# A change to a kernel

A Trainium2 kernel in Tile. Each change is traced through the code before it is run; then its result is given, and at the end why.

## The inputs

From the reference program:

~~~python
D_MODEL = 1024
BATCH = 1
SEQ = 1024
DEPTH = 1
D_MIX = D_MODEL
D_SSM = D_MIX // 2
D_ATTN = D_MIX // 2
SSM_GROUP_CH = 16
SSM_GROUPS = D_SSM // SSM_GROUP_CH
SSM_STATE = 64
HEAD_DIM = 64
N_HEADS = D_ATTN // HEAD_DIM
KV_HEADS = 2
Q_PER_KV = N_HEADS // KV_HEADS
WINDOW = 128
BLOCK = 128
D_PLE = 256
EPS = 1e-6
SPLIT_SIZES = (D_SSM, D_SSM, N_HEADS * HEAD_DIM, KV_HEADS * HEAD_DIM, KV_HEADS * HEAD_DIM, D_ATTN)
SPLIT_IDX = tuple(int(s) for s in np.cumsum(SPLIT_SIZES)[:-1])
D_IN = sum(SPLIT_SIZES)
kernel_name = "hymba_s5_swa_sink_alibi_layer"
_first_inputs = setup_inputs
_narrow_inputs = setup_inputs
~~~

The reference program's inputs, by name, type and shape:

~~~text
x: float32 [1, 1024, 1024]
p: float32 [1, 1, 1024, 256]
pre_norm_g: float32 [1, 1024]
w_in: float32 [1, 1024, 2304]
ssm_lam_re: float32 [1, 32, 64]
ssm_lam_im: float32 [1, 32, 64]
ssm_log_step: float32 [1, 32]
ssm_b_re: float32 [1, 32, 64, 16]
ssm_b_im: float32 [1, 32, 64, 16]
ssm_c_re: float32 [1, 32, 16, 64]
ssm_c_im: float32 [1, 32, 16, 64]
ssm_d: float32 [1, 512]
ssm_w_glu: float32 [1, 512, 512]
ssm_b_glu: float32 [1, 512]
attn_sinks: float32 [1, 8]
w_out: float32 [1, 1024, 1024]
post_norm_g: float32 [1, 1024]
pl_w_proj: float32 [1, 256, 1024]
pl_w_gate: float32 [1, 1024, 1024]
pl_b_gate: float32 [1, 1024]
~~~

## The kernel

This version passes the check below. Parts that the changes do not touch are left out, as marked.

~~~python
import math
from contextlib import ExitStack
from functools import partial
import numpy as np
import concourse.bass as bass
import concourse.tile as tile
from concourse import mybir
from concourse.masks import make_identity
F32 = mybir.dt.float32
F32R = mybir.dt.float32r
I32 = mybir.dt.int32
AF = mybir.ActivationFunctionType
ALU = mybir.AluOpType
AX = mybir.AxisListType
PSUM = bass.MemoryType.PSUM
DRAM = bass.MemoryType.DRAM
P = 128
D = 1024
T = 1024
KT = D // P
HALF = 512
G = 32
N = 64
PC = 16
CH = 8
NC = T // CH
EPS = 1e-6
HEADS = 8
NB = T // P
AHEAD = 20
BUFS = dict(t4=4, w_st=2, w_hi=4, w_lo=4, ta=2, mt=1, m=1, w=2, sw=2, qt=2, tz=2, co=2, si=2, u=2, e0=2, e1=1,
            coef=2, t7=2, stat=12, ps_mm=4, ps_tab=2, ps_w=1, ps_y=1)
MAGIC = 1.5 * 2.0**23
TWO_PI = 2.0 * math.pi
def _split_const(value, bits):
    m, e = math.frexp(value)
    return math.ldexp(math.floor(math.ldexp(m, bits)), e - bits)
PI_1 = _split_const(TWO_PI, 9)
PI_2 = _split_const(TWO_PI - PI_1, 11)
PI_3 = TWO_PI - PI_1 - PI_2
LN2_1 = _split_const(math.log(2.0), 11)
LN2_2 = math.log(2.0) - LN2_1
def layer_kernel(
    tc, x_in, xT, xS, pT, w_in, w_glu, w_out, w_gate, w_proj, vecs, sinks,
    lam_re, lam_im, log_step, bc, ssm_d, out,
):
    nc = tc.nc
    V, S, Q, PE = nc.vector, nc.scalar, nc.gpsimd, nc.tensor
    with ExitStack() as top:
        cp = top.enter_context(tc.tile_pool(name="const", bufs=1))
        mp = top.enter_context(tc.tile_pool(name="main", bufs=1))
        pp = top.enter_context(tc.tile_pool(name="psum", bufs=4, space=PSUM))
        dp = top.enter_context(tc.tile_pool(name="scratch", bufs=1, space=DRAM))
        w_in012 = [mp.tile([P, KT, P], F32, name="w_in012", tag="t4", bufs=BUFS["t4"]) for _ in range(3)]
        vec = cp.tile([P, 28], F32, name="vec")
        nc.scalar.dma_start(out=vec, in_=vecs)
        for i in range(3):
            nc.scalar.dma_start(out=w_in012[i][:, 0], in_=w_in[i][:, 0])
        ident = cp.tile([P, P], F32, name="ident")
        make_identity(nc, ident)
        g_pre, g_post = vec[:, 0:8], vec[:, 8:16]
        hb_gate = cp.tile([P, 8], F32, name="hb_gate")
        hb_glu = cp.tile([P, 4], F32, name="hb_glu")
        def t16(shape, dt, name):
            return mp.tile(shape, dt, name=name, tag="t16", bufs=7)
        def t4(shape, dt, name):
            return mp.tile(shape, dt, name=name, tag="t4", bufs=BUFS["t4"])
        def t2(shape, dt, name, tag):
            return mp.tile(shape, dt, name=name, tag=tag, bufs=BUFS[tag])
        def bank(tag, shape=(P, 512)):
            return pp.tile(list(shape), F32, name="ps_" + tag, tag=tag, bufs=BUFS["ps_" + tag])
        def split_to(hi, lo, t):
            S.activation(hi, t, AF.Copy)
            V.tensor_tensor(out=lo, in0=t, in1=hi.bitcast(F32), op=ALU.subtract)
        def load_part(hi, lo, src, ks, st=None):
            if st is None:
                st = t2([P, ks.stop - ks.start, P], F32, "w_st", "w_st")
            i = nc.sync.dma_start(out=st, in_=src[:, ks])
            split_to(hi, lo, st)
            return i
        w_last = []
        def load_split(src, kt):
            w = []
            for k in range(0, kt, 4):
                n = min(4, kt - k)
                hi = t2([P, n, P], F32R, "w_hi", "w_hi")
                lo = t2([P, n, P], F32R, "w_lo", "w_lo")
                w_last[:] = [load_part(hi, lo, src, slice(k, k + n))]
                w.append((hi, lo))
            return w
        def products(ps, w, act, ks, first=True, last=True):
            ah, al = act
            for n, (kw, ka) in enumerate(ks):
                wh, wl = (t[:, kw % 4, :] for t in w[kw // 4])
                f, l = first and n == 0, last and n == len(ks) - 1
                for h, o in enumerate(ps):
                    yield PE.matmul(o, lhsT=wh, rhs=ah(ka, h), start=f, stop=False)
                for h, o in enumerate(ps):
                    yield PE.matmul(o, lhsT=wh, rhs=al(ka, h), start=False, stop=False)
                for h, o in enumerate(ps):
                    yield PE.matmul(o, lhsT=wl, rhs=ah(ka, h), start=False, stop=l)
        def product(*args, **kw):
            for _ in products(*args, **kw):
                pass
        def by_half(tiles, n=4):
            return lambda k, h: tiles[k // n][:, k % n, h * HALF : (h + 1) * HALF]
        def over_partitions(sumsq, others):
            ps = bank("w")
            for t in range(8):
                PE.matmul(ps[:, t : t + 1], lhsT=sumsq[:, t * P : (t + 1) * P],
                          rhs=ones_col, start=True, stop=True)
                next(others, None)
            return ps[:, 0:8]
        def row_rstd(sums, name, between):
            v = cp.tile([P, 8], F32, name=name + "v")
            V.tensor_scalar(out=v, in0=sums, scalar1=1.0 / D, scalar2=EPS, op0=ALU.mult, op1=ALU.add)
            r = cp.tile([P, 8], F32, name=name + "r")
            V.tensor_scalar(out=r.bitcast(I32), in0=v.bitcast(I32), scalar1=-0.5, scalar2=float(0x5F3759DF), op0=ALU.mult, op1=ALU.add)
            V.tensor_scalar(out=v, in0=v, scalar1=-0.5, scalar2=None, op0=ALU.mult)
            e = cp.tile([P, 8], F32, name=name + "e")
            for _ in range(3):
                V.tensor_tensor(out=e, in0=r, in1=r, op=ALU.mult)
                V.tensor_tensor(out=e, in0=e, in1=v, op=ALU.mult)
                last = V.scalar_tensor_tensor(out=r, in0=e, scalar=1.5, in1=r, op0=ALU.add, op1=ALU.mult)
            if between:
                between(last)
            rb = t4([P, T], F32, name + "b")
            for h in range(2):
                pb = bank("yw"[h])
                for t in range(4):
                    PE.transpose(pb[:, t * P : (t + 1) * P],
                                 r[:, 4 * h + t : 4 * h + t + 1].broadcast_to([P, P]), ident)
                S.copy(out=rb[:, h * HALF : (h + 1) * HALF], in_=pb)
            return rb
        ones_col = cp.tile([P, 1], F32, name="ones_col")
        V.memset(ones_col, 1.0)
        S.activation(cp.tile([P, 1], F32, name="first"), ones_col, AF.Copy)
# ... lines 138 to 144 left out
        sums = cp.tile([P, 8], F32, name="sums")
        def place(k):
            return (x_st if k < 4 else x_sq)[:, k % 4, :]
        def load_x(k, t=slice(0, T)):
            st, hi, lo = place(k)[:, t], x_hi[k // 4][:, k % 4, t], x_lo[k // 4][:, k % 4, t]
            i = nc.sync.dma_start(out=st, in_=xT[k * P : (k + 1) * P, t])
            S.activation(hi, st, AF.Copy, scale=g_pre[:, k : k + 1])
            V.scalar_tensor_tensor(out=lo, in0=st, scalar=g_pre[:, k : k + 1],
                                   in1=hi.bitcast(F32), op0=ALU.mult, op1=ALU.subtract)
            return i
        def square_x(t):
            sq = place(t)
            i = nc.sync.dma_start(out=sq, in_=x_in[t * P : (t + 1) * P, :])
            S.activation(sq, sq, AF.Square, accum_out=sums[:, t : t + 1])
            return i
        u_dr = [dp.tile([P, CH, NC], F32, name=f"u_dr{c}") for c in range(4)]
        y_dr = [dp.tile([P, CH, NC], F32, name=f"y_dr{c}") for c in range(4)]
        z_dr = [dp.tile([P, CH, NC], F32, name=f"z_dr{c}") for c in range(4)]
        def by_step(t):
            return t.rearrange("p (c j) -> p c j", j=CH)
        def evac_u(c, ps):
            u_sb = t4([P, CH, NC], F32, "u_sb")
            for h, o in enumerate(ps):
                V.tensor_tensor(
                    out=u_sb[:, :, h * 64 : (h + 1) * 64].rearrange("p j c -> p c j"),
                    in0=by_step(o), in1=by_step(rstd[:, h * HALF : (h + 1) * HALF]), op=ALU.mult)
            nc.sync.dma_start(out=u_dr[c], in_=u_sb)
        def psum_pair(tag="mm"):
            return [bank(tag) for _ in range(2)]
        warm = bank("y")
        for _ in range(21):
            PE.transpose(warm[:, 0:P], ident, ident)
        w012 = []
        for i in range(2):
            w012.append([(t2([P, 4, P], F32R, "w_hi", "w_hi"), t2([P, 4, P], F32R, "w_lo", "w_lo")) for _ in range(2)])
        w2 = t16([P, 2, KT, P], F32R, "w_2")
        w012.append([(w2[:, 0, 4 * i : 4 * i + 4], w2[:, 1, 4 * i : 4 * i + 4]) for i in range(2)])
        ps012 = [psum_pair(), psum_pair(), psum_pair("tab")]
        def load_w(i, a, b):
            hi, lo = (t[:, a % 4 : a % 4 + b - a] for t in w012[i][a // 4])
            st = w_in012[i][:, a:b]
            if a:
                nc.sync.dma_start(out=st, in_=w_in[i][:, a:b])
            split_to(hi, lo, st)
        with tc.manual_schedule(engines={mybir.EngineType.Activation, mybir.EngineType.DVE}):
            load_x(0, slice(0, HALF))
            load_w(0, 0, 1)
# ... lines 192 to 204 left out
        def first_tiles(lo, hi):
            for h in range(2 if lo == 0 else 0):
                for i in range(3):
                    product([ps012[i][h]], w012[i], tuple(lambda k, _, f=f: f(k, h) for f in xact), [(0, 0)], last=False)
            for k in range(max(lo, 1), hi):
                for i in range(3):
                    product(ps012[i], w012[i], xact, [(k, k)], first=k == 0, last=k == KT - 1)
        chain, u_first = [], []
        with tc.manual_schedule(engines={mybir.EngineType.PE}):
            first_tiles(0, 4)
        def fourth_tile(ins):
            chain.append(ins)
            first_tiles(4, KT)
            with tc.high_priority():
                for ps in ps012:
                    u_sb = t4([P, CH, NC], F32, "u_sb")
                    for h, o in enumerate(ps):
                        S.copy(out=u_sb[:, :, h * 64 : (h + 1) * 64].rearrange("p j c -> p c j"), in_=by_step(o))
                    u_first.append(u_sb)
            w3.extend(load_split(w_in[3], KT))
            ps3.extend(psum_pair())
            product(ps3, w3, xact, [(k, k) for k in range(5)], last=False)
        w3, ps3 = [], []
        with tc.manual_schedule(engines={mybir.EngineType.PE}):
            with tc.high_priority():
                rstd = row_rstd(sums, "pre", fourth_tile)
            product(ps3, w3, xact, [(k, k) for k in range(5, KT)], first=False)
        with tc.high_priority():
            for c, u_sb in enumerate(u_first):
                V.tensor_tensor(out=u_sb, in0=u_sb, in1=rstd.rearrange("p (c j) -> p j c", j=CH), op=ALU.mult)
                nc.sync.dma_start(out=u_dr[c], in_=u_sb)
        def project(m):
            w = load_split(w_in[m], KT)
            ps = psum_pair()
            product(ps, w, xact, [(k, k) for k in range(KT)])
            return ps
        carved, carved_n = [], list(range(4))
        def small(shape, name):
            n = math.prod(shape[1:])
            if not carved or carved[1] + n > 512:
                carved[:] = [t2([P, 512], F32, "setup", ("co", "co", "si", "si")[carved_n.pop(0)]), 0]
            t = carved[0][:, carved[1] : carved[1] + n]
            carved[1] += n
            return t if len(shape) == 2 else t.rearrange("p (a b) -> p a b", b=shape[2])
        def kept(shape, name):
            return cp.tile(shape, F32, name=name)
        sgn = cp.tile([P, 1], F32, name="sgn")
# ... lines 252 to 257 left out
        for h in range(2):
            r = slice(64 * h, 64 * h + 64)
            nc.sync.dma_start(out=lam[r, 0, :], in_=lam_re)
            nc.sync.dma_start(out=lam[r, 1, :], in_=lam_im)
        nc.sync.dma_start(out=lst, in_=log_step.broadcast_to([P, G]))
        ddt = cp.tile([P, G], F32, name="ddt")
        nc.sync.dma_start(out=ddt, in_=ssm_d)
        setup_loads.close()
        def ts(o, i, s1, s2=None, op0=ALU.mult, op1=ALU.add):
            if s2 is None:
                V.tensor_scalar(out=o, in0=i, scalar1=s1, scalar2=None, op0=op0)
            else:
                V.tensor_scalar(out=o, in0=i, scalar1=s1, scalar2=s2, op0=op0, op1=op1)
        def tt(o, a, b, op):
            V.tensor_tensor(out=o, in0=a, in1=b, op=op)
        def stt(o, a, s, b, op0, op1):
            V.scalar_tensor_tensor(out=o, in0=a, scalar=s, in1=b, op0=op0, op1=op1)
        def exp_exact(x, n, name, minus_one=None):
# ... lines 276 to 293 left out
            return e
        step = exp_exact(lst, G, "st")
        ab = small([P, 2, G], "ab")
        tt(ab, lam, step.unsqueeze(1).broadcast_to([P, 2, G]), ALU.mult)
# ... lines 298 to 304 left out
        NA = 8
# ... lines 306 to 351 left out
        def cmul(o_re, o_im, a_re, a_im, b_re_, b_im_, shape, name):
            n = math.prod(shape[1:])
            def temp(tag):
                return t2([P, n], F32, name, tag).rearrange("p (a b) -> p a b", b=shape[2])
            t1, t2_, t3, t4_ = (temp(t) for t in ("qt", "qt", "w", "w"))
            tt(t1, a_re, b_re_, ALU.mult)
            tt(t2_, a_im, b_im_, ALU.mult)
            tt(t3, a_re, b_im_, ALU.mult)
            tt(t4_, a_im, b_re_, ALU.mult)
            tt(o_re, t1, t2_, ALU.subtract)
            tt(o_im, t3, t4_, ALU.add)
        def powers(lo, n, by):
            def b(t):
                return t[:, by : by + 1, :].broadcast_to([P, n, G])
            cmul(L_re[:, by + lo : by + lo + n, :], L_im[:, by + lo : by + lo + n, :],
                 L_re[:, lo : lo + n, :], L_im[:, lo : lo + n, :], b(L_re), b(L_im), [P, n, G], f"L{by}")
# ... lines 368 to 397 left out
        GB = 4
        WID = GB * NC
        def big(name, tag):
            return t2([P, WID], F32, name, tag)
        t7_dr = dp.tile([G // GB, GB, PC, 2 * CH, PC], F32, name="t7_dr")
# ... lines 403 to 407 left out
        last = cp.tile([P, PC], F32, name="last")
# ... lines 409 to 411 left out
        def of_in(L, c):
            return L[:, c * GB : c * GB + GB, :].unsqueeze(2).broadcast_to([P, GB, PC, CH])
        def of_out(L, c):
            return L[:, 1 : 1 + CH, c * GB : c * GB + GB].rearrange("p k g -> p g k").unsqueeze(3).broadcast_to([P, GB, CH, PC])
        def view_in(t):
            return t.rearrange("p (g q k) -> p g q k", k=CH, q=PC)
        def view_out(t):
            return t.rearrange("p (g k q) -> p g k q", k=CH, q=PC)
        def ev(t):
            return t.rearrange("p (g a b) -> p g a b", a=8, b=16)
        def per_in(b, n):
            return b["coef"][:, :, n, :].unsqueeze(3).broadcast_to([P, GB, PC, CH])
        def per_out(b, n):
            return b["coef"][:, :, n, :].unsqueeze(2).broadcast_to([P, GB, CH, PC])
        def inputs(b):
            c = b["c"]
            gs = slice(c * GB, (c + 1) * GB)
            U = b["U"] = t2([P, GB, NC], F32, "U", "u")
            nc.sync.dma_start(out=U, in_=u_dr[c // 2][(c % 2) * 64 : (c % 2) * 64 + 64].rearrange("(g q) j c -> (q j) g c", q=PC))
            coef = b["coef"] = t2([P, GB, 4, PC], F32, "coef", "coef")
            with tc.issue_after(loaded.ins):
                nc.sync.dma_start(out=coef, in_=bc[:, gs])
            t1, mt = big("t1", "ta"), big("mt", "mt")
            b["mt"] = mt
# ... lines 436 to 440 left out
            for g in range(GB):
                PE.transpose(ps[:, g * P : (g + 1) * P], mt[:, g * P : (g + 1) * P], ident)
            S.copy(out=m, in_=ps)
        def into_states(b):
# ... lines 445 to 448 left out
            for g in range(GB):
                PE.matmul(ps[:, g * NC : (g + 1) * NC], lhsT=m[:, g * P : (g + 1) * P], rhs=U[:, g, :],
                          start=True, stop=True)
            S.copy(out=w, in_=ps)
            b["w2"] = swapped(w, nc.scalar)
            ps = bank("tab")
            for g in range(GB):
                PE.matmul(ps[:, g * PC : (g + 1) * PC], lhsT=mt[:, g * P : (g + 1) * P],
                          rhs=coef[:, g, 2, :], start=True, stop=True)
            t7 = b["t7"] = t2([P, GB, PC], F32, "t7", "t7")
            tt(t7, last.unsqueeze(1).broadcast_to([P, GB, PC]),
               ddt[:, gs].unsqueeze(2).broadcast_to([P, GB, PC]), ALU.mult)
# ... lines 461 to 463 left out
            for g in range(GB):
                nc.sync.dma_start(out=bass.AP(tensor=t7_dr.tensor, offset=o + g * PC * n + n - PC, ap=[[n, PC], [-PC, CH], [1, PC]]), in_=t7[:, g, :])
            for g in range(GB):
                nc.sync.dma_start(out=tz[:, g * P : (g + 1) * P],
                                  in_=bass.AP(tensor=t7_dr.tensor, offset=o + g * PC * n + CH * PC, ap=[[n, PC], [-PC, CH], [1, P]]))
            a, qt = big("t2", "ta"), big("qt", "qt")
            tt(view_out(a), of_out(L_re, c), per_out(b, 2), ALU.mult)
            tt(view_out(qt), of_out(L_im, c), per_out(b, 3), ALU.mult)
# ... lines 472 to 476 left out
            def a_(t):
                return t[:, gs, :].unsqueeze(3).broadcast_to([P, GB, 8, 16])
            def b_(t):
                return t[:, gs, :].unsqueeze(2).broadcast_to([P, GB, 8, 16])
# ... lines 481 to 488 left out
        swaps = []
        def swapped(src, queue):
            dst = big("sw", "sw")
            queue.dma_start(out=dst[0:64], in_=src[64:128])
            swaps.append(queue.dma_start(out=dst[64:128], in_=src[0:64]))
            return dst
        def scan(b):
            w, w2, co, si, c = (b[n] for n in ("w", "w2", "co", "si", "c"))
            tt(w, w, co, ALU.mult)
            tt(w2, w2, si, ALU.mult)
            tt(w, w, w2, ALU.add)
            s = b["s"] = big("s", "w")
            for g in range(GB):
                V.tensor_tensor_scan(out=s[:, g * NC : (g + 1) * NC],
                                     data0=r8[:, c * GB + g : c * GB + g + 1].broadcast_to([P, NC]),
                                     data1=w[:, g * NC : (g + 1) * NC], initial=0.0, op0=ALU.mult, op1=ALU.add)
            b["s2"] = swapped(s, nc.sync)
        def outputs(b, behind):
            s, s2, co, si, c, U, tz, qt = (b[n] for n in ("s", "s2", "co", "si", "c", "U", "tz", "qt"))
            with ExitStack() as after:
                for i in behind:
                    after.enter_context(tc.issue_after(i.ins))
                tt(s, s, co, ALU.mult)
                tt(s2, s2, si, ALU.mult)
            tt(s, s, s2, ALU.subtract)
            y = t2([P, GB, NC], F32, "y", "sw")
            ps = bank("y")
            for g in range(GB):
                PE.matmul(ps[:, g * NC : (g + 1) * NC], lhsT=tz[:, g * P : (g + 1) * P], rhs=U[:, g, :],
                          start=True, stop=False)
                PE.matmul(ps[:, g * NC + 1 : (g + 1) * NC], lhsT=qt[:, g * P : (g + 1) * P],
                          rhs=s[:, g * NC : (g + 1) * NC - 1], start=False, stop=True)
            b["gelu"] = S.activation(y, ps.rearrange("p (g c) -> p g c", c=NC), AF.Gelu_apprx_tanh)
            for g in range(GB):
                r = (c % 2) * 64 + g * PC
                b["stored"] = nc.sync.dma_start(out=y_dr[c // 2][r : r + PC].rearrange("q i c -> i q c"), in_=y[:, g, :])
        def scaled(ps, t, scale=1.0):
            for h, o in enumerate(ps):
                hs = slice(h * HALF, (h + 1) * HALF)
                V.scalar_tensor_tensor(out=t[:, hs], in0=o, scalar=scale, in1=rstd[:, hs], op0=ALU.mult, op1=ALU.mult)
            return t
        def project_k():
            t = scaled(project(8), t4([P, T], F32, "k_f"))
            for kv in range(2):
                rows = slice(64 * kv, 64 * kv + 64)
                split_to(kk_hi[rows, kv, :], kk_lo[rows, kv, :], t[rows])
        def copy_k(kv, part):
            rows, other = slice(64 * kv, 64 * kv + 64), slice(64 - 64 * kv, 128 - 64 * kv)
            nc.sync.dma_start(out=part[other, kv, :].bitcast(F32), in_=part[rows, kv, :].bitcast(F32))
        def project_v():
            vt = scaled(project(9), t4([P, T], F32, "v_f"))
            for half in range(2):
                ps = bank("tab")
                for b in range(4):
                    PE.transpose(ps[:, b * P : (b + 1) * P], vt[:, (4 * half + b) * P : (4 * half + b + 1) * P], ident)
                S.copy(out=v_f[:, half * HALF : (half + 1) * HALF], in_=ps)
            V.tensor_tensor(out=v_step[:, P:T], in0=v_f[:, P:T], in1=v_f[:, 0 : T - P], op=ALU.subtract)
        def project_q(m):
            ps = project(14 + m)
            for h, o in enumerate(ps):
                hs = slice(h * HALF, (h + 1) * HALF)
                V.tensor_tensor(out=q_f[:, m, hs], in0=o, in1=rstd[:, hs], op=ALU.mult)
        def project_z_attn(m):
            t = scaled(project(10 + m), t4([P, T], F32, "z_half"), 0.5)
            z = z_att[:, m, :]
            S.activation(z, t, AF.Tanh)
            V.scalar_tensor_tensor(out=z, in0=z, scalar=1.0, in1=t, op0=ALU.add, op1=ALU.mult)
        def project_z_ssm(m):
            t = t4([P, CH, NC], F32, "z_half")
            for h, o in enumerate(project(4 + m)):
                hs = slice(h * HALF, (h + 1) * HALF)
                V.scalar_tensor_tensor(out=t[:, :, h * 64 : (h + 1) * 64].rearrange("p i c -> p c i"),
                                       in0=o.rearrange("p (c i) -> p c i", i=CH), scalar=0.5,
                                       in1=rstd[:, hs].rearrange("p (c i) -> p c i", i=CH), op0=ALU.mult, op1=ALU.mult)
            z = t4([P, CH, NC], F32, "z_tanh")
            S.activation(z, t, AF.Tanh)
            V.scalar_tensor_tensor(out=z, in0=z, scalar=1.0, in1=t, op0=ALU.add, op1=ALU.mult)
            nc.sync.dma_start(out=z_dr[m], in_=z)
        kk = t16([P, 2, 2, T], F32R, "kk")
        kk_hi, kk_lo = kk[:, 0], kk[:, 1]
        v_f = cp.tile([P, T], F32, name="v_f")
        v_step = cp.tile([P, T], F32, name="v_step")
# ... lines 571 to 574 left out
        k_copies = [partial(copy_k, kv, part) for kv in range(2) for part in (kk_hi, kk_lo)]
        with tc.high_priority(offset=AHEAD):
            inputs(batch[0])
            into_states(batch[0])
            phases(batch[0])
        project_k()
        tiles = ([project_v] + [partial(project_q, m) for m in range(4)] + [partial(project_z_attn, m) for m in range(4)]
                 + [partial(project_z_ssm, m) for m in range(2)])
        for c, b in enumerate(batch):
            with tc.high_priority(offset=AHEAD):
                following = batch[c + 1] if c + 1 < len(batch) else None
                if following:
# ... lines 587 to 592 left out
            for f in tiles[len(tiles) * c // len(batch) : len(tiles) * (c + 1) // len(batch)]:
                f()
                if k_copies and c > 1:
                    with tc.issue_after(w_last[0].ins):
                        k_copies.pop()()
        own = cp.tile([P, P], I32, name="own")
        Q.memset(own, 1)
        Q.affine_select(out=own, in_=own, compare_op=ALU.is_ge, fill=0, base=0, pattern=[[-1, P]], channel_multiplier=1)
        dist, near = (t2([P, P], F32, n, "coef") for n in ("dist", "near"))
        Q.iota(dist, pattern=[[-1, P]], base=P, channel_multiplier=1, allow_small_or_imprecise_dtypes=True)
        Q.iota(near, pattern=[[-1, P]], base=0, channel_multiplier=1, allow_small_or_imprecise_dtypes=True)
        V.copy_predicated(out=dist, mask=own, data=near)
        bias = [t2([P, 4, P], F32, "bias", "e0") for _ in range(2)]
        for h in range(HEADS):
            V.tensor_scalar(out=bias[h // 4][:, h % 4, :], in0=dist, scalar1=-8.0 * 2.0 ** (-(h + 1)), scalar2=None, op0=ALU.mult)
        sink = cp.tile([P, HEADS], F32, name="sink")
        nc.sync.dma_start(out=sink, in_=sinks.broadcast_to([P, HEADS]))
        V.tensor_scalar(out=sink, in0=sink, scalar1=-1.0, scalar2=None, op0=ALU.mult)
        own_t = cp.tile([P, P], F32, name="own_t")
        Q.memset(own_t, 1.0)
        Q.affine_select(out=own_t, in_=own_t, compare_op=ALU.is_ge, fill=0.0, base=0, pattern=[[1, P]], channel_multiplier=-1)
        def queries(b):
            qs = slice(b * P, (b + 1) * P)
            hi = t2([P, 4, P], F32R, "bq_hi", ("mt", "tz")[b % 2])
            lo = t2([P, 4, P], F32R, "bq_lo", ("m", "sw")[b % 2])
            split_to(hi, lo, q_f[:, :, qs])
            st = [t2([P, 4, P], F32R, "bq", t) for t in ("u", "si")]
            for kv in range(2):
                rows, other = slice(64 * kv, 64 * kv + 64), slice(64 - 64 * kv, 128 - 64 * kv)
                nc.gpsimd.dma_start(out=st[kv][rows].bitcast(F32), in_=hi[rows].bitcast(F32))
                nc.gpsimd.dma_start(out=st[kv][other].bitcast(F32), in_=lo[rows].bitcast(F32))
            return st
        def stat(name):
            return t2([P, 4], F32, name, "stat")
        class Unit:
            def __init__(self, i):
                self.b, self.half = divmod(i, 2)
                self.qs = slice(self.b * P, (self.b + 1) * P)
                self.ms = slice(2 * self.half, 2 * self.half + 2)
            def scores(self):
                b = self.b
                k0 = max(b - 1, 0) * P
                wk = b * P + P - k0
                self.sc = t2([P, 4, P + 1], F32, "sc", ("w", "co")[self.half])
                Q.tensor_copy(out=self.sc.rearrange("p (a b) s -> p a b s", a=2)[:, :, :, P],
                              in_=sink.rearrange("p (a b) -> p a b", a=2)[:, :, self.ms])
                self.ps = [bank("tab", (P, 2, 2 * P)) for _ in range(2)]
                for kv, ps in enumerate(self.ps):
                    for i in range(2):
                        o, l = ps[:, i, 0:wk], bq[b][kv][:, 2 * self.half + i, :]
                        PE.matmul(o, lhsT=l, rhs=kk_hi[:, kv, k0 : k0 + wk], start=True, stop=False)
                        PE.matmul(o, lhsT=l, rhs=kk_lo[:, kv, k0 : k0 + wk], start=False, stop=True)
                    if b == 0:
                        S.copy(out=self.sc[:, 2 * kv : 2 * kv + 2, 0:P], in_=ps[:, :, 0:P])
# ... lines 647 to 660 left out
                                           scalar=sink[:, h : h + 1], op0=ALU.add, op1=ALU.min, accum_out=mx[:, m : m + 1])
            def exponents(self):
                self.sm = stat("sm")
                for m in range(4):
                    S.activation(self.sc[:, m, :], self.sc[:, m, :], AF.Exp, bias=self.mx[:, m : m + 1], scale=-1.0,
                                 accum_out=self.sm[:, m : m + 1])
            def normalized(self):
                sc, sm = self.sc, self.sm
                V.reciprocal(out=sm, in_=sm)
                for m in range(4):
                    if self.half:
                        S.activation(sc[:, m, 0:P], sc[:, m, 0:P], AF.Copy, scale=sm[:, m : m + 1])
                    else:
                        V.tensor_scalar(out=sc[:, m, 0:P], in0=sc[:, m, 0:P], scalar1=sm[:, m : m + 1], scalar2=None, op0=ALU.mult)
            def transposed(self):
                pt = self.pt = bank("wy"[self.half])
                for m in range(4):
                    PE.transpose(pt[:, m * P : (m + 1) * P], self.sc[:, m, 0:P], ident)
                self.p = t2([P, 4, P], F32, "p", "ta")
                self.moved = S.copy(out=self.p, in_=pt.rearrange("p (m q) -> p m q", m=4))
            def parted(self):
                if self.b:
                    self.own = t2([P, 4, P], F32, "p_own", "qt")
                    V.tensor_tensor(out=self.own, in0=self.pt.rearrange("p (m q) -> p m q", m=4),
                                    in1=own_t.unsqueeze(1).broadcast_to([P, 4, P]), op=ALU.mult)
            def values(self):
                pv = self.pv = bank("wy"[self.half], (P, 2, P))
                parts = [(v_f, self.b - 1, self.p), (v_step, self.b, self.own)] if self.b else [(v_f, 0, self.p)]
                for n, (v, kb, p) in enumerate(parts):
                    for kv in range(2):
                        cols = slice(kb * P + 64 * kv, kb * P + 64 * kv + 64)
                        PE.matmul(pv[64 * kv : 64 * kv + 64], lhsT=v[:, cols], rhs=p[:, 2 * kv : 2 * kv + 2, :],
                                  start=n == 0, stop=n == len(parts) - 1)
            def gated(self):
                V.tensor_tensor(out=q_f[:, self.ms, self.qs], in0=self.pv, in1=z_att[:, self.ms, self.qs], op=ALU.mult)
        HC = CH // 2
        pieces = {}
        def at(n, f, *args):
            pieces.setdefault(n, []).append(partial(f, *args))
        ssm_end = batch[-1]
        def behind(i):
            return tc.issue_after(i.ins) if i else ExitStack()
        class SsmGate:
            def __init__(self, m, n):
                self.m = m
                at(n - 3, self.load)
                for k in range(KT):
                    at(n + k, self.multiply, k)
                for i, f in enumerate((self.scale, self.tanh, self.store)):
                    at(n + KT + i, f)
            def load(self):
                self.w = load_split(w_in[4 + self.m], KT)
            def multiply(self, k):
                if k == 0:
                    self.ps = psum_pair()
                product(self.ps, self.w, xact, [(k, k)], first=k == 0, last=k == KT - 1)
            def scale(self):
                t = self.t = t4([P, CH, NC], F32, "z_half")
                for h, o in enumerate(self.ps):
                    hs = slice(h * HALF, (h + 1) * HALF)
                    V.scalar_tensor_tensor(out=t[:, :, h * 64 : (h + 1) * 64].rearrange("p i c -> p c i"),
                                           in0=o.rearrange("p (c i) -> p c i", i=CH), scalar=0.5,
                                           in1=rstd[:, hs].rearrange("p (c i) -> p c i", i=CH), op0=ALU.mult, op1=ALU.mult)
            def tanh(self):
                self.z = t4([P, CH, NC], F32, "z_tanh")
                with behind(self.m == 3 and ssm_end["gelu"]):
                    S.activation(self.z, self.t, AF.Tanh)
            def store(self):
                V.scalar_tensor_tensor(out=self.z, in0=self.z, scalar=1.0, in1=self.t, op0=ALU.add, op1=ALU.mult)
                with behind(self.m == 3 and ssm_end["stored"]):
                    nc.sync.dma_start(out=z_dr[self.m], in_=self.z)
        class Glu:
            def __init__(self, hf, m, n):
                self.hf, self.m = hf, m
                at(n - 3, self.load)
                for k in range(2):
                    at(n + k, self.multiply, k)
                for i, f in enumerate((self.tanh, self.gate, self.split)):
                    at(n + 2 + i, f)
            def load(self):
                self.w = t2([P, 4, P], F32, "w_glu", "w_hi")
                with behind((self.hf, self.m) > (0, 1) and glu_in["last"]):
                    nc.sync.dma_start(out=self.w, in_=w_glu[self.m])
                self.zt = t4([P, 2, HALF], F32, "z_th")
                with behind(glu_in["last"]):
                    nc.sync.dma_start(out=self.zt[:, 0].rearrange("p (i c) -> p i c", i=HC), in_=z_dr[self.m][:, HC * self.hf : HC * self.hf + HC, :])
            def multiply(self, n):
                if n == 0:
                    self.ps = bank("mm")
                for k in (2 * n, 2 * n + 1):
                    PE.matmul(self.ps, lhsT=self.w[:, k, :], rhs=glu_in["y"][:, self.hf, k, :], start=k == 0, stop=k == 3)
            def tanh(self):
                S.activation(self.zt[:, 1], self.ps, AF.Tanh, bias=hb_glu[:, self.m : self.m + 1], scale=0.5)
            def gate(self):
                z, th = self.zt[:, 0], self.zt[:, 1]
                V.scalar_tensor_tensor(out=th, in0=th, scalar=1.0, in1=glu_in["y"][:, self.hf, self.m, :], op0=ALU.add, op1=ALU.mult)
                V.scalar_tensor_tensor(out=th, in0=th, scalar=0.5, in1=z, op0=ALU.mult, op1=ALU.mult)
            def split(self):
                hs = slice(self.hf * HALF, (self.hf + 1) * HALF)
                split_to(glu_out[0][:, self.m, hs], glu_out[1][:, self.m, hs], self.zt[:, 1])
        glu_in, glu_out = {}, []
        def load_y():
            y = glu_in["y"] = t16([P, 2, 4, HALF], F32, "y_all")
            for c, hf in [(c, hf) for c in range(4) for hf in range(2)]:
                with behind(swaps[-1]):
                    glu_in["last"] = nc.sync.dma_start(out=y[:, hf, c, :].rearrange("p (i c) -> p i c", i=HC), in_=y_dr[c][:, HC * hf : HC * hf + HC, :])
        n = 0
        for m in range(2, 4):
            SsmGate(m, n)
            n += KT
        at(n - 4, load_y)
        for hf in range(2):
            if hf == 0:
                at(n, lambda: glu_out.extend(t16([P, 4, T], F32R, f"m_{i}") for i in ("hi", "lo")))
            for m in range(4):
                Glu(hf, m, n)
                n += 2
        mixed = [None] * 2
        class OutHalf:
            def __init__(self, m, ns):
                self.m = m
                at(ns[0] - 3, self.load)
                for k, n in enumerate(ns):
                    at(n, self.multiply, k)
                at(ns[-1] + 1, self.store)
            def load(self):
                self.w = load_split(w_out[self.m][:, 0:4], 4)
            def multiply(self, k):
                if k == 0:
                    self.ps = psum_pair()
                product(self.ps, self.w, (by_half([glu_out[0]]), by_half([glu_out[1]])), [(k, k)], first=k == 0, last=k == 3)
            def store(self):
                if self.m % 4 == 0:
                    mixed[self.m // 4] = t16([P, 4, T], F32, "mixed")
                for h, o in enumerate(self.ps):
                    S.copy(out=mixed[self.m // 4][:, self.m % 4, h * HALF : (h + 1) * HALF], in_=o)
        for m in range(KT):
            OutHalf(m, [n, n + 1, n + 2, n + 6 + m] if m < 2 else range(n, n + 4))
            n += (3, 5)[m] if m < 2 else 4
        def run_pieces(lo, hi):
            for n in range(lo, hi):
                for f in pieces.get(n, ()):
                    f()
        units = [Unit(i) for i in range(2 * NB)]
        steps = ((Unit.gated, 14, 10), (Unit.values, 13, 9), (Unit.transposed, 7, 7), (Unit.parted, 7, 7), (Unit.normalized, 5, 5),
                 (Unit.exponents, 3, 3), (Unit.maxima, 1, 1), (Unit.scores, 0, 0))
        n, ahead, end = min(pieces), 1, max(pieces) + 1
        with tc.manual_schedule(engines={mybir.EngineType.PE}):
            bq = {0: queries(0)}
            run_pieces(n, ahead)
            n = ahead
            for t in range(4 * len(units) + steps[0][2]):
                for step, half, i in [(s, h, (t - lags[h]) // 4) for s, *lags in steps for h in range(2) if (t - lags[h]) % 4 == 0]:
                    if 0 <= i < len(units) and i % 2 == half:
                        with tc.high_priority(offset=AHEAD), behind(ssm_end["gelu"]):
                            step(units[i])
                if t % 8 == 1 and t // 8 + 1 < NB:
                    bq[t // 8 + 1] = queries(t // 8 + 1)
                if t % 8 != 5:
                    run_pieces(n, n + 1)
                    n += 1
            run_pieces(n, end)
        pls = []
        FIRST = 3
        def per_layer(m):
            if m < FIRST:
                w = load_split(w_proj[m], 2)
            else:
                w = [tuple(wp[:, n, m - FIRST] for n in range(2))]
            ps = psum_pair("tab" if m % 3 == 1 else "mm")
            yield from products(ps, w, (by_half([pt[:, 0]]), by_half([pt[:, 1]])), [(0, 0), (1, 1)])
            for o in ps:
                t = t2([P, HALF], F32, "pls", ("si", "u", "e0", "co", "tz", "qt", "w", "sw")[m])
                S.copy(out=t, in_=o)
                pls.append(t)
        pt = t16([P, 2, 2, T], F32R, "pt")
        for k in range(2):
            t = t4([P, T], F32, "p_st")
            nc.sync.dma_start(out=t, in_=pT[k * P : (k + 1) * P, :])
            split_to(pt[:, 0, k, :], pt[:, 1, k, :], t)
        for m in range(FIRST):
            for _ in per_layer(m):
                pass
        last_unit = ExitStack()
        last_unit.enter_context(tc.issue_after(units[-1].moved.ins))
        a_hi = t16([P, 4, T], F32R, "a_hi")
        a_lo = t16([P, 4, T], F32R, "a_lo")
        for b in range(NB):
            qs = slice(b * P, (b + 1) * P)
            split_to(a_hi[:, :, qs], a_lo[:, :, qs], q_f[:, :, qs])
        wp = t16([P, 2, KT - FIRST, 2, P], F32R, "wp")
        for a, b in ((FIRST, 6), (6, KT)):
            st = t4([P, b - a, 2, P], F32, "wp_st")
            nc.sync.dma_start(out=st, in_=w_proj[a:b].rearrange("m p k n -> p m k n"))
            split_to(wp[:, 0, a - FIRST : b - FIRST], wp[:, 1, a - FIRST : b - FIRST], st)
        last_unit.close()
        sumsq = t4([P, T], F32, "sumsq2")
        aact = (by_half([a_hi]), by_half([a_lo]))
        for m in range(KT):
            w = load_split(w_out[m][:, 4:KT], 4)
            ps = psum_pair("tab" if m % 3 == 1 else "mm")
            product(ps, w, aact, [(k, k) for k in range(4)])
# ... lines 863 to 865 left out
                def half(t):
                    return t.rearrange("p (j c) -> p j c", j=CH)[:, :, 64 * h : 64 * h + 64]
# ... lines 868 to 876 left out
        for i in range(2):
            load_part(*w2[i], w_gate[2], slice(4 * i, 4 * i + 4))
        w_first = [load_split(w_gate[m], KT) for m in range(2)] + [w2]
        h_hi, h_lo = zip(*[[t16([P, 4, T], F32R, f"h_{n}{i}") for n in ("hi", "lo")] for i in range(2)])
        hact = (by_half(h_hi), by_half(h_lo))
        lows = []
        def make_h(k):
            x2 = t4([P, T], F32, "x2")
            nc.sync.dma_start(out=x2, in_=xS[k * P : (k + 1) * P, :])
            for t in [slice(0, HALF), slice(HALF, T)] if k == 0 else [slice(0, T)]:
                hk = mixed[k // 4][:, k % 4, t]
                with ExitStack() as after:
                    if k:
                        after.enter_context(tc.issue_after((sums2 if k == 1 else lows[k - 2]).ins))
# ... lines 891 to 894 left out
                low = V.tensor_tensor(out=lo, in0=hk, in1=hi.bitcast(F32), op=ALU.subtract)
            lows.append(low)
            return sum2
        def finish(m, o, h, a=0, n=HALF):
            hs = slice(h * HALF + a, h * HALF + a + n)
            t = t2([P, HALF], F32, "o_t", "ta")[:, 0:n]
            S.activation(t, o, AF.Tanh, bias=hb_gate[:, m : m + 1], scale=0.5)
            V.scalar_tensor_tensor(out=t, in0=t, scalar=1.0, in1=pls[2 * m + h][:, a : a + n], op0=ALU.add, op1=ALU.mult)
            V.scalar_tensor_tensor(out=t, in0=t, scalar=0.5, in1=mixed[m // 4][:, m % 4, hs], op0=ALU.mult, op1=ALU.add)
            nc.sync.dma_start(out=out[m * P : (m + 1) * P, hs], in_=t)
        with tc.manual_schedule(engines={mybir.EngineType.PE}):
            others = (s for m in range(FIRST, KT) for s in per_layer(m))
            def some(n):
                for _ in range(n):
                    next(others)
            some(12)
            with tc.high_priority():
                rstd2 = row_rstd(over_partitions(sumsq, others), "post", lambda _: some(8))
            for _ in others:
                pass
            with tc.high_priority(offset=2 * AHEAD):
                sums2 = make_h(0)
                make_h(1)
            ps_first = [psum_pair("tab" if m == 2 else "mm") for m in range(3)]
            for k in range(KT):
                if k > 1:
                    with tc.high_priority(offset=2 * AHEAD):
                        make_h(k)
                for i in range(3):
# ... lines 924 to 927 left out
        for m in range(3, KT):
            w = load_split(w_gate[m], KT)
            ps = psum_pair("tab" if m % 3 == 2 else "mm")
            if m < KT - 1:
# ... lines 932 to 935 left out
            for h, a, n in ((0, 0, HALF), (1, 0, HALF // 2), (1, HALF // 2, HALF // 2)):
                o = ps[h] if a == 0 else bank("tab")
                piece = tuple(lambda k, _, f=f: f(k, h)[:, a : a + n] for f in hact)
                with tc.manual_schedule(engines={mybir.EngineType.PE}):
                    product([o[:, 0:n]], w, piece, [(k, k) for k in range(KT)])
                finish(m, o[:, 0:n], h, a, n)
def _blocks(w, kt):
    k, m = w.shape
    return np.ascontiguousarray(w.reshape(kt, P, m // P, P).transpose(2, 1, 0, 3))
def _pairs(a, axis):
    a = np.moveaxis(a, axis, 0)
    a = a.reshape((2, 4, 64) + a.shape[1:]).swapaxes(0, 1).reshape(a.shape)
    return np.moveaxis(a, 0, axis)
def kernel(x, p, pre_norm_g, w_in, ssm_lam_re, ssm_lam_im, ssm_log_step, ssm_b_re, ssm_b_im,
           ssm_c_re, ssm_c_im, ssm_d, ssm_w_glu, ssm_b_glu, attn_sinks, w_out, post_norm_g,
           pl_w_proj, pl_w_gate, pl_b_gate):
    import concourse.bacc as bacc
    from concourse.bass_utils import run_bass_kernel_spmd as run
    def c(a):
        return np.ascontiguousarray(a)
    x, p, w_in = np.asarray(x), np.asarray(p), np.asarray(w_in)[0]
    u, zs, q, k, v, za = np.split(w_in, [512, 1024, 1536, 1664, 1792], axis=1)
    w_in = np.concatenate([u, zs, k, v, _pairs(za, 1), _pairs(q, 1)], axis=1)
    wo = np.asarray(w_out)[0]
    wo = np.concatenate([wo[:512], _pairs(wo[512:], 0)], axis=0)
    def steps(a):
        return c(a.reshape(-1, NC, CH).transpose(0, 2, 1).reshape(-1, T))
    def cols(a):
        return np.asarray(a)[0].reshape(-1, P).T
    b_re, b_im = (np.asarray(a)[0].transpose(1, 0, 2) for a in (ssm_b_re, ssm_b_im))
    c_re, c_im = (np.asarray(a)[0].transpose(2, 0, 1) for a in (ssm_c_re, ssm_c_im))
    ins = {
        "x": c(x[0]), "xT": c(x[0].T), "xS": steps(x[0].T), "pT": steps(p[0, 0].T),
        "w_in": _blocks(w_in, 8), "w_glu": _blocks(np.asarray(ssm_w_glu)[0], 4),
        "w_out": _blocks(wo, 8), "w_gate": _blocks(np.asarray(pl_w_gate)[0], 8),
        "w_proj": _blocks(np.asarray(pl_w_proj)[0], 2),
        "vecs": c(np.concatenate([cols(pre_norm_g), cols(post_norm_g), cols(pl_b_gate), cols(ssm_b_glu)], axis=1)),
# ... lines 973 to 979 left out
    args = [nc.dram_tensor("in_" + n, a.shape, mybir.dt.from_np(a.dtype), kind="ExternalInput").ap() for n, a in ins.items()]
    out = nc.dram_tensor("out_T", (D, T), F32, kind="ExternalOutput").ap()
    with tile.TileContext(nc, schedule_with_timeline_sim=True) as tc:
        layer_kernel(tc, *args, out)
    r = run(nc, [{"in_" + n: a for n, a in ins.items()}], core_ids=[0])
    return c(r.results[0]["out_T"].reshape(D, CH, NC).transpose(2, 1, 0)).reshape(1, T, D)
~~~

## The check

Each version is built for the chip and then run in the instruction-level simulator with its race detector on. The run must end, and the outputs must be finite and agree with the reference within bounds. A version can fail by a data race, a semaphore race, a deadlock, NaN or inf, wrong values, a read of memory that it has not written, or a refusal by the build. The simulator fills memory that was never written with NaN and refuses most reads of bytes that still belong to an earlier tile. Tile gives a tile its slot at its first write; tiles of one tag take their slots in the order in which the code first writes them, while other ready work may be reordered; a deadlock over slots is found when the kernel is built.

## Change 1, to the kernel above

~~~diff
--- before.py
+++ after.py
@@ -78,6 +78,18 @@
             i = nc.sync.dma_start(out=st, in_=src[:, ks])
             split_to(hi, lo, st)
             return i
+        def load_blocks(src, kt):
+            st = []
+            for k in range(0, kt, 4):
+                st.append(t2([P, 4, P], F32, "w_st", "w_st"))
+                nc.sync.dma_start(out=st[-1], in_=src[:, k : k + 4])
+            return st
+        def split_blocks(st):
+            w = []
+            for t in st:
+                w.append(tuple(t2([P, 4, P], F32R, n, n) for n in ("w_hi", "w_lo")))
+                split_to(*w[-1], t)
+            return w
         w_last = []
         def load_split(src, kt):
             w = []
@@ -703,13 +715,16 @@
         class SsmGate:
             def __init__(self, m, n):
                 self.m = m
-                at(n - 3, self.load)
+                at(n - 5, self.load)
+                at(n - 2, self.halves)
                 for k in range(KT):
                     at(n + k, self.multiply, k)
                 for i, f in enumerate((self.scale, self.tanh, self.store)):
                     at(n + KT + i, f)
             def load(self):
-                self.w = load_split(w_in[4 + self.m], KT)
+                self.w = load_blocks(w_in[4 + self.m], KT)
+            def halves(self):
+                self.w = split_blocks(self.w)
             def multiply(self, k):
                 if k == 0:
                     self.ps = psum_pair()
@@ -732,7 +747,7 @@
         class Glu:
             def __init__(self, hf, m, n):
                 self.hf, self.m = hf, m
-                at(n - 3, self.load)
+                at(n - 4, self.load)
                 for k in range(2):
                     at(n + k, self.multiply, k)
                 for i, f in enumerate((self.tanh, self.gate, self.split)):
@@ -779,12 +794,15 @@
         class OutHalf:
             def __init__(self, m, ns):
                 self.m = m
-                at(ns[0] - 3, self.load)
+                at(ns[0] - 5, self.load)
+                at(ns[0] - 2, self.halves)
                 for k, n in enumerate(ns):
                     at(n, self.multiply, k)
                 at(ns[-1] + 1, self.store)
             def load(self):
-                self.w = load_split(w_out[self.m][:, 0:4], 4)
+                self.w = load_blocks(w_out[self.m][:, 0:4], 4)
+            def halves(self):
+                self.w = split_blocks(self.w)
             def multiply(self, k):
                 if k == 0:
                     self.ps = psum_pair()
@@ -802,10 +820,10 @@
                 for f in pieces.get(n, ()):
                     f()
         units = [Unit(i) for i in range(2 * NB)]
-        steps = ((Unit.gated, 14, 10), (Unit.values, 13, 9), (Unit.transposed, 7, 7), (Unit.parted, 7, 7), (Unit.normalized, 5, 5),
+        steps = ((Unit.gated, 14, 10), (Unit.values, 13, 9), (Unit.transposed, 7, 7), (Unit.parted, 8, 8), (Unit.normalized, 5, 5),
                  (Unit.exponents, 3, 3), (Unit.maxima, 1, 1), (Unit.scores, 0, 0))
         n, ahead, end = min(pieces), 1, max(pieces) + 1
-        with tc.manual_schedule(engines={mybir.EngineType.PE}):
+        with tc.manual_schedule(engines={mybir.EngineType.PE, mybir.EngineType.DVE, mybir.EngineType.Activation}):
             bq = {0: queries(0)}
             run_pieces(n, ahead)
             n = ahead
~~~

### Trace

1. The diff, hunk by hunk.
   - `load_blocks` / `split_blocks` are new: DMAs into `w_st` (2 slots), then ACT and DVE splits into `w_hi` / `w_lo` (4 slots each).
   - `SsmGate`: load moves from n-3 to n-5, the splits go to n-2.
   - `Glu.load` moves from n-3 to n-4. It touches tag `w_hi` (`w_glu`) and tag `t4` (`z_th`).
   - `OutHalf`: load at ns[0]-5, splits at ns[0]-2.
   - `Unit.parted` goes from lag 7 to lag 8. It touches tag `qt` and PSUM tags `w` / `y`.
   - `manual_schedule` around the unit/piece loop now also covers DVE and Activation, so those two queues follow the written order.

2. Piece numbers. `n = 0`; `SsmGate(2, 0)` and `SsmGate(3, 8)` leave n = 16. `load_y` is at 12. The eight `Glu` objects have n = 16, 18, ..., 30, and n ends at 32. `OutHalf` 0 uses 32, 33, 34, 38; `OutHalf` 1 uses 35, 36, 37, 42; `OutHalf` 2 uses 40 to 43; the later ones step by 4, up to 60 to 63 for m = 7.

3. Shapes and names of the new helpers. `load_blocks(w_in[4 + self.m], KT)` takes k = 0 and 4, each [P, 4, P], and the `OutHalf` source has 4 blocks, so k = 0 only. `split_blocks` returns (hi, lo) pairs, which `products` unpacks from `w[kw // 4]`. `self.w` is replaced by `halves` at n-2, before `multiply` at n. The bytes are written before they are read.

4. Can `w_st` run out? Gate 2 loads two tiles at -5 and splits them at -2. Gate 3 loads at 3 and splits at 6. `OutHalf` 0 loads at 27 and splits at 30; `OutHalf` 1 loads at 30, after `halves` of 0 in the list, and splits at 33. For m = 7 the load is at 55 and the split at 58. At most two tiles are live, which is the slot count.

5. Can `w_hi` run out under fixed order? Gate 2 holds two until pieces 3 and 7; gate 3 takes two at 6, which fills all four at most. Gate 3's are last read at 11 and 15. `Glu` j takes one at 12+2j and reads it last at 17+2j, so three are live at once; at 12 and 14 these sit on gate 2's two freed slots, at 16 on a slot freed at 11. At piece 30, `OutHalf` 0 joins the last `Glu` only. At 38, `OutHalf` 0 multiplies its last k before `halves` of 2 in the list. Never above four.

6. `parted` at lag 8. For even unit i: transposed at t = 4i+7, parted at 4i+8, values at 4i+13, gated at 4i+14, next `w` use at 4i+15. For odd i: 4i+7, 4i+8, 4i+9, 4i+10. `values` allocates a new `w` or `y` bank and writes it only after `parted` has been traced, so the old `pt` has all its readers in front. `p_own` in `qt`: units i and i+1 (i even) write at 4i+8 and 4i+12, and both are read at 4i+13. Two slots suffice.

7. `queries`. `queries(b+1)` comes at t = 8b+1; its `u` and `si` tiles need those of b-1, whose last `scores` is at 8b-4. That comes earlier on PE. This place holds.

8. Now tag `t4`, with `t4=4`. Its users in the loop are `z_half` (scale), `z_tanh` (tanh) and `z_th` (`Glu.load`). One more tile is live: `rb = t4([P, T], F32, name + "b")` is returned as `rstd`, and `SsmGate.scale` still reads `rstd[:, hs]`. Gate 2 runs at 8, 9, 10: `rstd`, `z_half`, `z_tanh` make three, and two of them are freed after `store` at 10.

9. Do the earlier `Glu` loads fit with gate 3? Gate 3 has scale at 16, tanh at 17, store at 18. `Glu` 0 has load at 12, tanh 18, gate 19, split 20. `Glu` 1 has load at 14 and split at 22. `Glu` 2 has load at 16. In piece 16, `SsmGate(3).scale` was registered before `Glu` 2's `load`. The first writes of `t4` tiles are then:
   - piece 12: `z_th` of `Glu` 0; live with `rstd`: 2.
   - piece 14: `z_th` of `Glu` 1; live: 3.
   - piece 16: `z_half` of gate 3; live: 4. After scale, `rstd` has had its last reader and leaves: 3.
   - piece 16: `z_th` of `Glu` 2 takes that slot; live: 4.
   - piece 17: `z_tanh` of gate 3; a fifth tile is wanted.

10. Can one of the four leave before piece 17's `S.activation(self.z, self.t, AF.Tanh)`?
   - `z_half`: its last reader is `store`'s `scalar_tensor_tensor`, which also reads `self.z`, so it needs the tanh first.
   - `z_th` of `Glu` 0: it is freed by `split` at 20, which needs `gate` at 19, which needs `S.activation(self.zt[:, 1], ...)` at 18. That activation stands behind the gate's tanh on ACT.
   - `z_th` of `Glu` 1 and 2 are freed at 22 and 24, behind the same ACT instruction.

   No slot leaves before the instruction that wants it.

11. Might another order avoid it? Tiles of one tag are first written in code order, so `z_tanh` cannot go ahead of `Glu` 2's `z_th`. With ACT left free, `Glu` 0's tanh, gate and split could have run before gate 3's tanh and released a slot; the new `manual_schedule` set takes that away. `Glu` 2's DMA waits on `glu_in["last"]`, the y loads, which only delays its claim.

12. Check of the count against the passing version. With loads at n-3 the `z_th` tiles come at 13, 15 and 17, and in piece 17 gate 3's `tanh` is listed before `Glu` 2's load. Then `z_tanh` takes the slot that `rstd` leaves, exactly four live. The single-piece shift of `Glu.load` is what puts a fifth tile in.

13. Left-out parts lie in `maxima`, `inputs`, `into_states` and others; the names they may use in `t4` could only add tiles. The cycle of steps 9 and 10 rests on printed lines.

14. Weighing. The staging, the `w_hi` slots, `parted` and `queries` all close. The `t4` cycle is independent of timing: gate 3's tanh waits for a slot that only instructions behind it on ACT, or dependent on it, can free. It is met while slots are assigned at the build, before any value or race is seen. The forecast is a deadlock.

Verdict before the run: it deadlocks (chance of passing: 4 in 100).

### Result

The version deadlocked.

~~~text
DeadlockException: Deadlock detected!
Tile w_st_3008 (needed by I-3009, InstDMACopy from kernel.py::85) is waiting for a slot of tag 'w_st' (without tag= or offset=, a tile's tag is its name) of pool 'main' (bufs=2); all of that tag's slots are held by w_st_2831, w_st_2901.
Tile sc_2853 (needed by I-2854, InstTensorCopy from kernel.py::649) is waiting for a slot of tag 'w' of pool 'main' (bufs=2); all of that tag's slots are held by sc_2557, sc_2705.
Tile z_tanh_2609 (needed by I-2610, InstActivation from kernel.py::742) is waiting for a slot of tag 't4' of pool 'main' (bufs=4); all of that tag's slots are held by z_half_2597, z_th_2505, z_th_2553, z_th_2607.
Tile sc_2932 (needed by I-2933, InstTensorCopy from kernel.py::649) is waiting for a slot of tag 'co' of pool 'main' (bufs=2); all of that tag's slots are held by sc_2637, sc_2781.
Tile w_glu_2759 (needed by I-2760, InstDMACopy from kernel.py::758) is waiting for a slot of tag 'w_hi' of pool 'main' (bufs=4); all of that tag's slots are held by w_glu_2605, w_glu_2631, w_glu_2683, w_glu_2723.
If the tiles on a line above must be live at the same time, raise bufs= for their tag or give some of them another tag.
  line 1000, in kernel: with tile.TileContext(nc, schedule_with_timeline_sim=True) as tc:
~~~

## Trying a fix

Steps 9 and 10 already found this: `z_tanh_2609` wants a fifth `t4` slot while `z_half_2597`, `z_th_2505`, `z_th_2553` and `z_th_2607` hold all four. Step 12 names the setter, `Glu.load` at n-4; restoring n-3 puts gate 3's tanh ahead of the third `z_th` claim.

~~~diff
--- before.py
+++ after.py
@@ -748,5 +748,5 @@
             def __init__(self, hf, m, n):
                 self.hf, self.m = hf, m
-                at(n - 4, self.load)
+                at(n - 3, self.load)
                 for k in range(2):
                     at(n + k, self.multiply, k)
~~~

In piece 17 `z_tanh` takes the slot left by `rstd`, then the third `z_th` waits for `z_half`, freed by `store` at 18. The fourth, at 19, takes the slot of `z_tanh` after its DMA. The `w_hi` loads move to 13, 15, 17 and on, still at most four live. The staged loads, `parted` at 8 and both fixed queues stay. The remaining risk is a second fault in left-out lines or in the fixed DVE and ACT order. Chance of passing: 85 in 100.

The patched version passed the check.

The run confirms that restoring the one line is enough for this check; the patched version was not run on a chip. The patch cures the fault. It gives up the earlier `Glu.load`, and with it the earlier claim of `w_glu`. Raising `t4` in `BUFS` from 4 to 5 is another place to mend, at 4 KiB more per partition, and whether that space is there was not tested.

## Why change 1 failed

The deciding rule is the one that the check states: tiles of one tag are first written in code order. A tile that finds all of its tag's slots held is therefore safe only if one of them can be freed without the instruction that waits for it. Before the change, `load` at n-3 put the third `z_th` behind the gate's tanh in piece 17, so the slot that `rstd` leaves went to `z_tanh`, and `store` freed the next ones.

On a chip. The build stops while the instructions are being ordered, so no program exists and nothing reaches a chip.

The trace in hindsight. The forecast of a deadlock was right. Steps 9, 10 and 12 decided it, and they hold. Step 12 is now borne out by a run, since the patched version differs from the failing one only in the piece of `Glu.load`.

Step 11 is wrong to name ACT alone. With DVE still in written order, `Glu` 0's `gate` of piece 19 stands behind the `scalar_tensor_tensor` of gate 3's `store` in piece 18, which reads `self.z` and so needs gate 3's tanh. Both queues would have to be left free for `Glu` 0 to release its slot first, and no run shows that version.

Step 7 leans on `scores`. The patched version keeps the block staging, `parted` at lag 8 and the widened `manual_schedule`, so the doubts of steps 4, 6 and 7 are settled for this check. Step 5's count for `w_hi` was made with the `Glu` loads one piece earlier. The failing build stopped before it could confirm that placing.

To carry over. When a change fixes the order of an engine or moves a first write, list every first write and last read of each tag concerned, in written order, including a long-lived tile such as `rstd`. Then check that no tile needs a slot that only instructions behind its first write on a fixed queue, or dependent on it, can free.
